# A change to a kernel

A Trainium2 kernel in raw Bass. Each change is traced through the code before it is run; then its result is given, and at the end why.

## The inputs

From the reference program:

~~~python
D_MODEL = 2048
BATCH = 1
SEQ = 256
DEPTH = 1
MIX_WIDTH = D_MODEL
DIFF_WIDTH = MIX_WIDTH // 2
MLA_WIDTH = MIX_WIDTH - DIFF_WIDTH
DIFF_HEAD_DIM = 64
DIFF_V_DIM = 2 * DIFF_HEAD_DIM
DIFF_HEADS = DIFF_WIDTH // DIFF_V_DIM
DIFF_ROT_DIM = DIFF_HEAD_DIM // 4
ROPE_THETA = 500000.0
LAMBDA_INIT_STD = 0.1
MLA_V_DIM = 128
MLA_HEADS = MLA_WIDTH // MLA_V_DIM
MLA_NOPE_DIM = 128
MLA_ROPE_DIM = 64
MLA_ROPE_THETA = 10000.0
Q_LORA_RANK = D_MODEL // 4
KV_LORA_RANK = D_MODEL // 8
D_FF = 4 * D_MODEL
Q_BLOCK = 128
NORM_EPS = 1e-6
N_MOD = 6
DIFF_Q_COLS = DIFF_HEADS * 2 * DIFF_HEAD_DIM
DIFF_K_COLS = DIFF_HEADS * 2 * DIFF_HEAD_DIM
DIFF_V_COLS = DIFF_HEADS * DIFF_V_DIM
IN_COLS = DIFF_Q_COLS + DIFF_K_COLS + DIFF_V_COLS + Q_LORA_RANK + KV_LORA_RANK + MLA_ROPE_DIM
HEAD_DIM = 128
MOBA_HEADS = 8
MOBA_BLOCK = 256
MOBA_TOPK = 3
DSA_HEADS = 8
IDX_HEADS = 16
IDX_DIM = 64
DSA_TOPK_MAX = 256
D_FF_2 = 4 * D_MODEL
ROPE_THETA_2 = 10000.0
Q_CHUNK = 32
RMS_EPS = 1e-6
def setup_inputs(seed=0):
    out = dict(first_inputs(seed))
    for name, value in second_inputs(seed + 1).items():
        if name != "x":
            out[name + "_2"] = value
    return out
def setup_inputs(seed=0):
    import zlib
    import numpy as np
    out = dict(_drawn_inputs(seed))
    spreads = {}
    factors = {'g_norm_mix': 5.476,
     'lambda_q1': 3.966,
     'lambda_k1': 5.527,
     'lambda_q2': 8.0,
     'lambda_k2': 8.0,
     'g_diff_sub': 4.765,
     'g_q_a': 8.0,
     'g_kv_a': 6.742,
     'g_norm_ffn': 2.827,
     'g_pre_mix_2': 2.905,
     'g_post_mix_2': 16.339,
     'g_pre_ffn_2': 49.662,
     'g_post_ffn_2': 89.151}
    for name, (base, spread) in spreads.items():
        noise = np.random.default_rng([zlib.crc32(name.encode()), seed]).standard_normal(out[name].shape)
        drawn = base * np.exp(spread * noise) if base else spread * noise
        out[name] = __import__('jax').numpy.asarray(drawn.astype(out[name].dtype))
    for name, factor in factors.items():
        out[name] = (out[name] * factor).astype(out[name].dtype)
    return out
~~~

## The kernel

This version passes the check below. Parts that the changes do not touch are left out, as marked.

~~~python
from contextlib import ExitStack
import numpy as np
import concourse.bass as bass
from concourse import mybir
ALU = mybir.AluOpType
ACT = mybir.ActivationFunctionType
AX = mybir.AxisListType
F32 = mybir.dt.float32
F32R = mybir.dt.float32r
I32 = mybir.dt.int32
P = 128
D = 2048
S = 256
QT = S // P
KT = D // P
# ... lines 16 to 20 left out
FF = 4 * D
QUARTERS = FF // D
# ... lines 23 to 30 left out
CK = 2
NC = 512
CHUNK = CK * NC
FULL, HALF = KT // CK, KT // CK // 2
# ... lines 35 to 52 left out
    first, chunk, group = {}, 0, 0
    for name, groups, chunks in phases:
        first[name] = (chunk, group)
        chunk, group = chunk + chunks, group + groups
# ... lines 57 to 106 left out
def build(nc, A, out, at):
    first = plan()
# ... lines 109 to 117 left out
    with ctx:
        def sb(name, shape, dt=F32):
            return ctx.enter_context(nc.sbuf_tensor(name, shape, dt))
        def sem(name):
            return ctx.enter_context(nc.semaphore(name))
        xT = sb("xT", [P, KT, S])
        acts = sb("acts", [P, KT, 2 * S], F32R)
# ... lines 125 to 145 left out
        f_acts = sb("f_acts", [P, KT, 2 * S], F32R)
        ps = ctx.enter_context(nc.psum_tensor("ps", [P, 8, 512], F32))
# ... lines 148 to 151 left out
        halves = lambda x: x.rearrange("p (a n) -> p a n", a=2) if len(x.shape) == 2 else x.rearrange("p k (a n) -> p k a n", a=2)
        natural = lambda x: x.rearrange("p (n a) -> p a n", a=2) if len(x.shape) == 2 else x.rearrange("p k (n a) -> p k a n", a=2)
# ... lines 154 to 182 left out
        stat_piece = [sq_sum, cross[:, :, :], sq_piece[0], sq_sum]
# ... lines 184 to 196 left out
        consts_landed, x_landed, out_stored = sem("consts_landed"), sem("x_landed"), sem("out_stored")
        raw_landed = [sem(f"raw_landed{i}") for i in range(RAW)]
        start_landed = [sem(f"start_landed{i}") for i in range(START)]
        ada_landed = [[sem(f"ada_landed{e}{i}") for i in range(ADA)] for e in range(2)]
        gate_landed = [sem(f"gate_landed{i}") for i in range(3)]
        late_landed = [[sem(f"late_landed{e}{i}") for i in range(ADA)] for e in range(2)]
# ... lines 203 to 214 stand in the diff
        scale_tiles = ([ada_ring[u][:, :] for u in range(2)]
                      + [proj[:, 8 + 4 * k:12 + 4 * k, :].rearrange("p t n -> p (t n)") for k in range(4)])
        scale_landed = [sem(f"scale_landed{i}") for i in range(6)]
        pair_landed = [sem(f"pair_landed{i}") for i in range(PAIRS)]
        vecs_turned, vecs_ready, silu_exp = (sem(n) for n in ("vecs_turned", "vecs_ready", "silu_exp"))
        lam_exp_in, lam_exp, lam_row, lam_spread, lam_ready = (sem(n) for n in ("lam_exp_in", "lam_exp", "lam_row", "lam_spread", "lam_ready"))
        pos_ready, pos_spread, pos_copied, pool_step, angle_ready, sin_ready = (
            sem(n) for n in ("pos_ready", "pos_spread", "pos_copied", "pool_step", "angle_ready", "sin_ready"))
        x_turned, x_ready = sem("x_turned"), sem("x_ready")
        dve_link = sem("dve_link")
        sq_ready, sq_added, sum_spread, normed, n_hi, acts_ready = (
            sem(n) for n in ("sq_ready", "sq_added", "sum_spread", "normed", "n_hi", "acts_ready"))
        mean_ready, root_taken = sem("mean_ready"), sem("root_taken")
        rows_block, turned_block, mods_block = sem("rows_block"), sem("turned_block"), sem("mods_block")
        y_cleared = sem("y_cleared")
        stat_copied = sem("stat_copied")
        stat_ready, stat_read, rs_diagonal, rs_spread = (sem(n) for n in ("stat_ready", "stat_read", "rs_diagonal", "rs_spread"))
        x_updated = sem("x_updated")
        shift_step, shift_roped = sem("shift_step"), sem("shift_roped")
        turned, rope_step, roped, scored, masked, row_max, neg_max, exp_done, inv_sum, second_scaled, probs_ready = (
            sem(n) for n in ("turned", "rope_step", "roped", "scored", "masked", "row_max", "neg_max", "exp_done",
                             "inv_sum", "second_scaled", "probs_ready"))
        p_turned, pT_ready, pv_done, o_stored = (sem(n) for n in ("p_turned", "pT_ready", "pv_done", "o_stored"))
        dn_sq, dn_sum, dn_diagonal, dn_spread, dn_normed, dn_hi = (
            sem(n) for n in ("dn_sq", "dn_sum", "dn_diagonal", "dn_spread", "dn_normed", "dn_hi"))
        o_hi, o_split = sem("o_hi"), sem("o_split")
        wi_turned, wi_copied, ix_scored, ix_relu, ix_summed = (
            sem(n) for n in ("wi_turned", "wi_copied", "ix_scored", "ix_relu", "ix_summed"))
        y_turned, y_copied = sem("y_turned"), sem("y_copied")
# ... lines 244 to 255 left out
        half_landed = [sem(f"half_landed{i}") for i in range(RING)]
        half_used = sem("half_used")
# ... lines 258 to 280 left out
        def reach(t):
            return (t + 1) * P
        def step_out(i):
# ... lines 284 to 289 stand in the diff
            return ps[:, b:b + 4, :]
        OUT1 = [(4 * h + q, q, HALF * h + c) for h in range(2) for q in range(4) for c in range(HALF)]
        out1_first = {g: min(p for p, (h, q, c) in enumerate(OUT1) if h == g) for g, q, c in OUT1}
        out1_last = {g: max(p for p, (h, q, c) in enumerate(OUT1) if h == g) for g, q, c in OUT1}
        out1_done = [max(p for p, (h, r, c) in enumerate(OUT1) if r == q) for q in range(4)]
        BATCHES = QT * IDX_HEADS // 4
        def index_batches(g):
            return {} if not 1 <= g <= BATCHES // 2 else {1: 2 * g - 2, 6: 2 * g - 1}
# ... lines 298 to 304 stand in the diff
            count += {"mix": 3}.get(name, 0)
        def pieces_of(name):
            tiles = norm_tiles[name]
            if name == "mix":
                return [(t, t + 2) for t in range(0, KT, 2)]
            if tiles < KT:
                return [(0, tiles)]
            return [(0, 1), (1, 2), (2, 4), (4, 8), (8, 12), (12, 16)]
        norm_tiles = dict(NORMS)
        split0, count = {}, 0
        for name, tiles in NORMS:
            if name in SPLIT_NORMS:
                split0[name] = count
                count += len(pieces_of(name))
# ... lines 319 to 324 stand in the diff
        def _(sp):
            def load(dst, src):
                sp.dma_start(dst, src).then_inc(consts_landed, 16)
            load(consts[:, :], A["consts"])
            for k, rows in enumerate(VEC_ROWS):
# ... lines 330 to 347 left out
            def chunk(n, d, *parts):
                if n >= RAW:
                    sp.wait_ge(lo_ready, n - RAW + 1 + d)
                for dst, src in parts:
                    sp.dma_start(dst, src).then_inc(raw_landed[n % RAW], 16)
# ... lines 353 to 450 left out
            feed_forward("ff1", tiled["w_ff1"], tiled["w_ff2"])
# ... lines 452 to 465 left out
            feed_forward("ff2", tiled["w_ff1_2"], tiled["w_ff2_2"])
# ... lines 467 to 473 left out
        def _(pool):
# ... lines 475 to 517 left out
            for k, inv in enumerate(("inv_m", "inv_d")):
                link(nc.gpsimd.tensor_scalar(ang[0], pos, const(inv), None, ALU.mult))
                for s, lead in enumerate((0.25, 0.0)):
# ... lines 521 to 524 left out
                    src = ang[0]
                    for c in (c1, c2, c3):
                        link(nc.gpsimd.tensor_scalar(ang[2], ang[1], -c, None, ALU.mult))
                        link(nc.gpsimd.tensor_tensor(a, src, ang[2], ALU.add))
                        src = a
# ... lines 530 to 557 left out
        def _(act):
# ... lines 559 to 566 left out
            def group(n, g, per=FULL, d=0, dg=0, kind="plain", up=0, dup=0, tile=None, batches={}, after={}):
                for c in range(per):
                    split_chunk(n + c + SPLIT, d)
                    if c in after:
                        after[c]()
                    if c in batches:
                        index_relu(batches[c])
                if kind == "up":
                    act.wait_ge(acts_ready, split_done["ffn" if up < 4 * QUARTERS else "preffn"])
                    act.wait_ge(weights_used, n + per + d)
                    act.wait_ge(group_out, g + dg)
                    nc.scalar.activation(halves(cross[:, :, :]), natural(wide_banks(g)[:, :, 0:S]), ACT.Copy).then_inc(first_copied, 1)
                    act.wait_ge(squared, up + 1 + dup)
                    nc.scalar.activation(f_acts[:, tile, 0:S], cross[:, :, :], ACT.Copy).then_inc(ff_hi, 1)
                if kind == "gate":
                    act.wait_ge(weights_used, n + per + d)
                    act.wait_ge(group_out, g)
                    nc.scalar.activation(halves(cross[:, :, :]), natural(out_banks(g)), ACT.Exp, scale=-1.0).then_inc(gate_exp, 1)
# ... lines 585 to 591 left out
            def square(name, q, src):
# ... lines 593 to 595 left out
                dst = sq_piece[q % 2] if q else sq_sum
                nc.scalar.activation(dst[:, 0:b - a, :], src[:, a:b, :], ACT.Square).then_inc(sq_ready, 1)
            def loop(phase, pairs, per=FULL, kind="plain"):
                n0, g0 = first[phase]
                with act.Fori(0, pairs) as i:
                    for u in range(2):
                        group(n0 + u * per, g0 + u, per, i * (2 * per), i * 2, kind=kind)
            def piece_square(name, q, src):
# ... lines 604 to 609 stand in the diff
            def warm_root():
                nc.scalar.activation(work[:, 6, 1000:1002], ones[:, 0:2], ACT.Sqrt)
            def squared_groups(phase, name, src, g1=0, warm=False):
                n0, g0 = first[phase]
                for q in range(4):
                    after = {4: warm_root} if warm and q == 2 else {}
# ... lines 616 to 621 stand in the diff
            def root(dst, mean):
                roots[0] += 1
                act.wait_ge(mean_ready, roots[0])
                nc.scalar.activation(dst, mean, ACT.Sqrt).then_inc(root_taken, 1)
            def norm_root():
                root(rstd, rstd2)
            def norm_split(name, tile0=0, shift=None, tmp=norm_tmp):
                for q, (a, b) in enumerate(pieces_of(name)):
                    act.wait_ge(normed, split0[name] + q + 1)
                    if shift is None:
                        nc.scalar.activation(acts[:, tile0 + a:tile0 + b, 0:S], tmp[:, a:b, :], ACT.Copy).then_inc(n_hi, 1)
# ... lines 633 to 756 left out
            def mla_hi(i):
                act.wait_ge(pv_done, KINDS["mla"][0] + i + 1)
                nc.scalar.activation(acts[:, 8 + 4 * i:12 + 4 * i, 0:S], mla_out(i), ACT.Copy).then_inc(o_hi, 1)
# ... lines 760 to 776 left out
            def heads_hi(i):
                act.wait_ge(weights_used, first["moba"][0] - FULL + 2 * i + 2)
                act.wait_ge(o_stored, 4 + i + 1)
                nc.scalar.activation(acts[:, 4 * i:4 * i + 4, 0:S], proj[:, QUERY[i]:QUERY[i] + 4, :], ACT.Copy).then_inc(o_hi, 1)
            def gated_hi(q):
                n0, g0 = first["dsa"]
                act.wait_ge(weights_used, n0 if q < 2 else n0 + 3 * HALF + 2 * (q - 1))
                act.wait_ge(group_out, g0 + q + 1)
                nc.scalar.activation(acts[:, 4 * q:4 * q + 4, 0:S], proj[:, GATE[q]:GATE[q] + 4, :], ACT.Copy).then_inc(o_hi, 1)
            def output_square(q):
                act.wait_ge(group_out, first["out1"][1] + OUT1[out1_done[q]][0] + 1)
                piece_square("ffn", q, xT)
# ... lines 789 to 792 left out
            hooks.update({out1_done[q] + 1: lambda q=q: output_square(q) for q in range(3)})
            hooks[18] = warm_root
            hooks[27] = lambda: copy_sums(4)
            for p in range(len(OUT1)):
# ... lines 797 to 803 stand in the diff
            norm_split("ffn", shift=3)
            def feed_forward(phase, up0, name, src):
                n0, g0 = first[phase]
                def up_groups(n, g, k, dn, dg, dk):
                    with act.Fori(0, 2) as i:
                        for u in range(2):
                            group(n + FULL * u, g + u, FULL, dn + i * (2 * FULL), dg + i * 2, kind="up", up=k + u, dup=dk + i * 2,
# ... lines 811 to 879 left out
        def _(dve):
# ... lines 881 to 893 left out
            def ada(u, n, place, d=0, dcol=None, pairs=0):
# ... lines 895 to 898 left out
                if s < 8:
                    tile = inner_ring[e][u]
                    dve.wait_ge(ada_landed[e][u], 16 * ((n - 5 * KT) // 2 + 1) + pairs * 16)
# ... lines 902 to 912 left out
                V.scalar_tensor_tensor(part, tile[:, :].unsqueeze(1), col, part, ALU.mult, ALU.add).then_inc(ada_used, 1)
# ... lines 914 to 918 left out
            def finish_row(seg):
                dve.wait_ge(seg_reduced, seg - 1)
                b = VEC["b_ada"] + seg * KT
# ... lines 922 to 928 stand in the diff
                        split_chunk(n + c + SPLIT, d)
                    for h in range(c * ada_steps // per, (c + 1) * ada_steps // per):
                        ada(h % ADA, *adas[h // ADA])
                    if middle is not None and c == MIDDLE + 1:
                        middle()
                    if c in after:
# ... lines 935 to 942 stand in the diff
                    split_chunk(n + per - 1 + SPLIT, d)
            def plain(dst):
                def run(left):
                    V.tensor_copy(halves(dst), natural(left)).then_inc(group_out, 1)
                return run
            def values(dst):
                def run(left):
                    V.tensor_copy(halves(dst), natural(left.rearrange("p (t j) n -> p t (j n)", t=QT))).then_inc(group_out, 1)
                return run
            def residual(tiles, gate):
                def run(left):
# ... lines 954 to 959 stand in the diff
                    dve.wait_ge(first_copied, k + 1 + dk)
                    V.tensor_tensor(halves(cross[:, :, :]), halves(cross[:, :, :]), natural(left[:, :, S:2 * S]), ALU.add).then_inc(ff_summed, 1)
                    dve.wait_ge(ff_summed, k + 1 + dk)
                    V.scalar_tensor_tensor(cross[:, :, :], cross[:, :, :], 0.0, cross[:, :, :], ALU.max, ALU.mult).then_inc(squared, 1)
                    dve.wait_ge(ff_hi, k + 1 + dk)
                    V.tensor_tensor(f_acts[:, tile, S:2 * S], cross[:, :, :], f_acts[:, tile, 0:S].bitcast(F32), ALU.subtract)\
                        .then_inc(group_out, 1)
                return run
            def down_wide(tile, k, dk):
                def run(left):
                    V.tensor_tensor(halves(y[:, tile, :]), halves(y[:, tile, :]), natural(left[:, :, 0:S]), ALU.add).then_inc(down_half, 1)
                    dve.wait_ge(down_half, k + 1 + dk)
                    V.tensor_tensor(halves(y[:, tile, :]), halves(y[:, tile, :]), natural(left[:, :, S:2 * S]), ALU.add).then_inc(group_out, 1)
                return run
            def down(tile):
                def run(left):
                    V.tensor_tensor(halves(y[:, tile, :]), halves(y[:, tile, :]), natural(left), ALU.add).then_inc(group_out, 1)
                return run
            def gates(tile, k):
                def run(left):
                    dve.wait_ge(gate_exp, k + 1)
                    V.tensor_scalar(cross[:, :, :], cross[:, :, :], 1.0, None, ALU.add).then_inc(gate_plus, 1)
                    dve.wait_ge(gate_plus, k + 1)
                    V.reciprocal(proj[:, tile, :], cross[:, :, :]).then_inc(group_out, 1)
                return run
            def times_gate(tile):
                def run(left):
                    V.tensor_tensor(halves(proj[:, tile, :]), halves(proj[:, tile, :]), natural(left), ALU.mult).then_inc(group_out, 1)
                return run
            def add_gated(tile, other, k):
                def run(left):
                    dve.wait_ge(group_out, first["dsa"][1] + k)
                    V.tensor_tensor(halves(cross[:, :, :]), halves(proj[:, other, :]), natural(left), ALU.mult).then_inc(gated, 1)
                    dve.wait_ge(gated, k + 1)
                    V.tensor_tensor(proj[:, tile, :], proj[:, tile, :], cross[:, :, :], ALU.add).then_inc(group_out, 1)
# ... lines 995 to 1048 left out
            mod = lambda seg, t: mods[:, seg * KT + t:seg * KT + t + 1]
# ... lines 1050 to 1327 left out
            def heads_low(i):
                dve.wait_ge(o_hi, 2 + i + 1)
                V.tensor_tensor(acts[:, 4 * i:4 * i + 4, S:2 * S], proj[:, QUERY[i]:QUERY[i] + 4, :],
                                acts[:, 4 * i:4 * i + 4, 0:S].bitcast(F32), ALU.subtract).then_inc(o_split, 1)
            def gated_low(q):
                dve.wait_ge(o_hi, 2 + STEPS + q + 1)
                V.tensor_tensor(acts[:, 4 * q:4 * q + 4, S:2 * S], proj[:, GATE[q]:GATE[q] + 4, :],
                                acts[:, 4 * q:4 * q + 4, 0:S].bitcast(F32), ALU.subtract).then_inc(o_split, 1)
# ... lines 1336 to 1351 left out
            for p, (g, q, c) in enumerate(OUT1):
                if p < len(OUT1) - 1:
                    split_chunk(n0 + p + SPLIT)
                if p in hooks:
# ... lines 1356 to 1362 stand in the diff
            dve.wait_ge(stat_ready, stat_at["ffn"] + 1)
            inverse_root(stat_cols[:, 0:QT], 1.0 / D, tok(0), tok(1), tok(2))
            spread_root(tok(0))
            dve.wait_ge(mod_ready, 3)
            dve.wait_ge(rs_spread, 1)
            norm_split("ffn", xT, ffn_scale[0], lambda t: mod(3, t), ps[:, 5, 0:S])
            def up_groups(n, g, k, dn=0, dg=0, dk=0, adas=lambda i, u: ()):
                with dve.Fori(0, 2) as i:
                    for u in range(2):
                        group(n + FULL * u, g + u, FULL, dn + i * (2 * FULL), dg + i * 2, adas=adas(i, u),
                              out=up(bass.ds(i * 8 + 4 * u, 4), k + u, dk + i * 2), wide=True)
            def down_groups(n, g, k, dn, dg, dk, adas):
                with dve.Fori(0, 2) as i:
                    for u in range(2):
                        group(n + FULL * u, g + u, FULL, dn + i * (2 * FULL), dg + i * 2, adas=adas(i, u),
                              out=down_wide(bass.ds(i * 8 + 4 * u, 4), k + u, dk + i * 2), wide=True)
# ... lines 1379 to 1385 stand in the diff
            n0, g0 = first["ff1"]
            with dve.Fori(0, QUARTERS - 1) as q:
                def tiles(k0):
                    return lambda i, u: [(5 * KT + k0 + 2 * u + e, q * 2, q * KT + i * 4, q * KT + i * 4, q * (KT // 2) + i * 2) for e in range(2)]
                up_groups(n0, g0, 0, q * (8 * FULL), q * 8, q * 4, tiles(0))
                down_groups(n0 + 4 * FULL, g0 + 4, 0, q * (8 * FULL), q * 8, q * 4, tiles(8))
            premix = []
# ... lines 1393 to 1410 left out
            e = QUARTERS - 1
            for u in range(4):
                group(n0 + (8 * e + u) * FULL, g0 + 8 * e + u, out=up(slice(4 * u, 4 * u + 4), 4 * e + u, 0), wide=True,
                      after=gate_halves(u, {} if u else {5: middle_segments}))
            def add_partial(q):
# ... lines 1416 to 1422 stand in the diff
            inverse_root(sums[:, :, 0], 1.0 / D, tok(0), tok(1), tok(2))
            link(V.tensor_tensor(tok(4), tok(0), tok(0), ALU.mult))
# ... lines 1425 to 1431 left out
            dve.wait_ge(acts_ready, split_done["premix"])
            dve.wait_ge(rs_spread, 3)
            def final_update(q):
                def run():
                    for t in range(4 * q, 4 * q + 4):
                        last = V.scalar_tensor_tensor(xT[:, t, :], xT[:, t, :], vec("g_final", t), ps[:, 4, 0:S], ALU.mult, ALU.mult)
                    last.then_inc(x_updated, 1)
# ... lines 1439 to 1441 left out
            def index_sum(b):
# ... lines 1443 to 1445 left out
                for j in range(4):
# ... lines 1447 to 1449 left out
                    V.scalar_tensor_tensor(score, index_relued[b % 2][:, j, 0:reach(t)], wi[:, t, h:h + 1], score,
                                           ALU.mult, ALU.add).then_inc(ix_summed, 1)
            def rotated_groups(phase, phase_v, q0, v0, m0, start=None, batches=lambda g: {}, after={}):
# ... lines 1453 to 1457 left out
                for u in range(2):
                    group(n0 + FULL * u, g0 + u, out=values(vtok(v0)[:, :, u * NC:(u + 1) * NC]), batches=batches(4 + u),
                          adas=[(m0 + 4 + 2 * u + k, 2) for k in range(2)],
# ... lines 1461 to 1506 left out
            for q in range(4):
                group(n0 + q * HALF, g0 + q, HALF, out=add_gated(slice(GATE[q], GATE[q] + 4), slice(GATE[4 + q], GATE[4 + q] + 4), q),
                      adas=[(10 * KT + 4 + q, 4, 0)], after={3: lambda q=q: gated_low(q - 1)} if q else {})
            gated_low(3)
# ... lines 1511 to 1517 stand in the diff
                link(last)
            def post(name, bank):
# ... lines 1520 to 1523 left out
                for q in range(4):
                    tile = slice(4 * q, 4 * q + 4)
                    link(V.tensor_tensor(y[:, tile, :], y[:, tile, :], spread(ps[:, bank, 0:S], 4), ALU.mult))
                    V.tensor_tensor(xT[:, tile, :], xT[:, tile, :], y[:, tile, :], ALU.add).then_inc(x_updated, 1)
            post_cols("g_post_mix_2", 8, 3)
            g0 = first["o2"][1]
            def output_after(q):
                hooks = {4: lambda: scale_piece("post", g0 + q - 1, q - 1, 3)} if q else {}
                if q == 3:
# ... lines 1533 to 1539 stand in the diff
            dve.wait_ge(mod_ready, 9)
            scale = scale_cols(4, "g_pre_ffn_2", 10)
            dve.wait_ge(stat_ready, stat_at["preffn"] + 1)
# ... lines 1543 to 1563 left out
            squared_groups("ff2", "postffn", 8 * e + 4, lambda q: (), lambda q: down(slice(4 * q, 4 * q + 4)), down_after)
# ... lines 1565 to 1567 left out
        def _(pe):
# ... lines 1569 to 1575 left out
            def free(g, dg=0):
                if g >= 2:
                    pe.wait_ge(group_out, g - 1 + dg)
            def product(h, l, right, out, start, stop):
                right_hi, right_lo = moved(right[:, 0:S]), moved(right[:, S:2 * S])
# ... lines 1581 to 1586 stand in the diff
                for c in range(FULL):
                    slot = (n + c) % SPLIT
                    pe.wait_ge(lo_ready, n + c + 1 + d)
                    h = hi[slot][:, :].rearrange("p (t n) -> p t n", n=NC)
                    l = lo[slot][:, :].rearrange("p (t n) -> p t n", n=NC)
                    for t in range(CK):
                        k = CK * c + t
                        if fresh and k in fresh:
                            pe.wait_ge(*fresh[k])
                        both = src[:, k, :].rearrange("p (w a n) -> p w n a", w=2, a=2)
                        for j in range(4):
                            js = slice(j * P, (j + 1) * P)
                            M(out[:, j, :], h[:, t, js], both, start=k == 0, stop=False)
                            last = M(out[:, j, 0:S], l[:, t, js], moved(src[:, k, 0:S]), start=False, stop=k == KT - 1)
                    last.then_inc(weights_used, 1)
# ... lines 1602 to 1621 stand in the diff
                    if middle is not None and c == MIDDLE:
                        middle()
                    if c in batches:
                        index_batch(batches[c])
                    if c in after:
                        after[c]()
                    if pairs and n + c in pair_after:
                        pair(pair_after[n + c])
# ... lines 1630 to 1638 left out
            def value_group(n, g, middle=None, batches={}, pairs=False, after={}):
                free(g)
                for c in range(FULL):
# ... lines 1642 to 1648 left out
                    last.then_inc(weights_used, 1)
# ... lines 1650 to 1685 left out
            def spread_sum(name, bank=4):
                tiles = norm_tiles[name]
# ... lines 1688 to 1691 left out
                tiles = min(tiles, 4)
# ... lines 1693 to 1732 left out
            def start_chunk(n):
# ... lines 1734 to 1739 left out
                for t in range(CK):
                    k = 8 * b + CK * c + t
                    for j in range(4):
                        js = slice(j * P, (j + 1) * P)
# ... lines 1744 to 1877 left out
            for c in range(4):
# ... lines 1879 to 1894 left out
                last.then_inc(weights_used, 1)
                if c == 0:
                    head_spread()
                if c == 1:
                    pe.wait_ge(dn_normed, 1)
# ... lines 1900 to 1907 stand in the diff
            def gather_stats(name):
                width = 2 if name == "final" else 1
                pe.wait_ge(stat_copied, stat_at[name] + 1)
# ... lines 1911 to 1937 left out
            def second_scores():
                mla_values(0)
                pe.wait_ge(group_out, first["out1"][1])
# ... lines 1941 to 1945 left out
            pe.wait_ge(group_out, first["kvb"][1] + 2)
# ... lines 1947 to 1954 left out
            for p, (g, q, c) in enumerate(OUT1):
                if p == out1_first[g]:
# ... lines 1957 to 1959 left out
                pe.wait_ge(lo_ready, n0 + p + 1)
                slot = (n0 + p) % SPLIT
# ... lines 1962 to 1971 stand in the diff
                if p in hooks:
                    hooks[p]()
# ... lines 1974 to 1996 left out
            def step_values(i):
                pe.wait_ge(pT_ready, 2 * (STEP0 + i) + 2)
                pe.wait_ge(group_out, first["gates"][1])
# ... lines 2000 to 2030 left out
            def quarter(n0, g0, dq, fresh=None, last=False):
# ... lines 2032 to 2034 left out
                with pe.Fori(0, 2) as i:
                    for u in range(2):
                        wide_group(n0 + (4 + u) * FULL, g0 + 4 + u, dq * (8 * FULL) + i * (2 * FULL), dq * 8 + i * 2, src=f_acts,
                                   fresh={KT - 4: (group_out, dq * 8 + (g0 + 4))} if u == 0 else None)
            def feed_forward(phase, name, after):
# ... lines 2040 to 2044 left out
                if phase == "ff1":
                    def middle_sums():
                        pe.wait_ge(group_out, g0)
# ... lines 2048 to 2052 left out
                        wide_group(n0 + FULL * u, g0 + u, after={} if u else {2: middle_sums, 4: lambda: turn_sums(5), 5: lambda: turn_sums(6, ready=3), 6: lambda: turn_sums(7, ready=3)})
                else:
                    with pe.Fori(0, 2) as i:
# ... lines 2056 to 2062 stand in the diff
            gather_stats("final")
            idle_products(4)
            spread_root(ps[:, 5, 0:S])
# ... lines 2066 to 2079 left out
            def rotated_groups(phase, phase_v, q0, fresh=None, start=None, batches=lambda g: {}, after={}):
                n0, g0 = first[phase]
                for g in range(4):
                    group(n0 + FULL * g, g0 + g, fresh=fresh if g == 0 else None, batches=batches(g), after=after if g == 0 else {},
                          middle=None if g else start)
                n1, g1 = first[phase_v]
# ... lines 2086 to 2093 left out
            def start_index():
                pe.wait_ge(group_out, first["ki2"][1] + 1)
# ... lines 2096 to 2106 left out
            idle_turns()
            loop("moba", 2, HALF, fresh={0: (o_split, 4), 4: (o_split, 5)})
            loop("dsa", 2, HALF, 8, fresh={0: (o_split, 6), 4: (o_split, 7)})
# ... lines 2110 to 2116 stand in the diff
            idle_products(2, 2)
            spread_root(ps[:, 5, 0:S])
            sum_rows(10, 2)
            for q in range(4):
                idle_products(1, 2)
                piece_stats("preffn", q)
# ... lines 2123 to 2128 left out
            def last_sum():
                pe.wait_ge(group_out, first["ff2"][1] + 8 * QUARTERS - 4)
# ... lines 2131 to 2161 left out
~~~

## The check

Each version is built for the chip and then run in the instruction-level simulator with its race detector on. The run must end, and the outputs must be finite and agree with the reference within bounds. A version can fail by a data race, a semaphore race, a deadlock, NaN or inf, wrong values, a read of memory that it has not written, or a refusal by the build. The simulator fills memory that was never written with NaN and refuses most reads of bytes that still belong to an earlier tile. The race detector takes semaphore waits and drains, with what follows from them, as order. Queue order serves between TensorE's matmuls and transposes, except in the row-tile case below; on another engine it does not order a compute instruction's write after an earlier compute instruction's read, whatever the distance. It also counts as data races, when nothing orders them, two engines on one PSUM bank and 32-partition quadrant, reads included; two matmuls from different row tiles of one tiling mode into one bank and quadrant; and two Pool instructions in which different Q7 cores both read or both write the same 16 partitions, the cores being counted from each operand's start partition. A wait on an engine's compute instruction covers its earlier compute instructions. Most reads of SBUF or PSUM bytes last written under another tensor's name are refused, padding included.

## Change 1, to the kernel above

~~~diff
--- before.py
+++ after.py
@@ -203,12 +203,13 @@
         hi_ready, lo_ready, weights_used = sem("hi_ready"), sem("lo_ready"), sem("weights_used")
         group_out = sem("group_out")
         squared, ff_hi, gate_exp, gate_plus, gated = (sem(n) for n in ("squared", "ff_hi", "gate_exp", "gate_plus", "gated"))
+        tile_done, tile_out, tile_squared = (sem(n) for n in ("tile_done", "tile_out", "tile_squared"))
         first_copied, ff_summed, down_half = (sem(n) for n in ("first_copied", "ff_summed", "down_half"))
         ada_used, acc_cleared, seg_reduced, mod_ready = (sem(n) for n in ("ada_used", "acc_cleared", "seg_reduced", "mod_ready"))
         wide_ready, rows_summed, rows_copied = sem("wide_ready"), sem("rows_summed"), sem("rows_copied")
         SUMMED = {seg: k + 1 for k, seg in enumerate((4, 5, 6, 7, 8, 9, 10, 11))}
         SUM_BANK = {4: 5, 5: 4, 6: 5, 7: 6, 8: 6, 9: 4, 10: 6, 11: 4}
-        TURN_BANK = {4: 7, 5: 7, 6: 4, 7: 5, 8: 7, 9: 4, 10: 7, 11: 7}
+        TURN_BANK = {4: 5, 5: 7, 6: 4, 7: 5, 8: 7, 9: 4, 10: 7, 11: 7}
         SUM_ROWS = {4: proj[:, 8:10, :], 8: proj[:, 48:50, :], 9: work[:, 0, 0:NC], 10: work[:, 0, 0:NC], 11: work[:, 2, 0:NC]}
         SUM_ROWS.update({5 + k: proj[:, 48 + 2 * k:50 + 2 * k, :] for k in range(3)})
         SUM_ROWS = {seg: v if seg in (9, 10, 11) else v.rearrange("p a n -> p (a n)") for seg, v in SUM_ROWS.items()}
@@ -284,6 +285,8 @@
             return step_banks(i, 0).rearrange("p b (j n) -> p (b j) n", n=S)
         def out_banks(g, tiles=4):
             return ps[:, 2 * (g % 2):2 * (g % 2) + 2, :].rearrange("p b (j n) -> p (b j) n", n=S)[:, 0:tiles, :]
+        def tile_banks(g):
+            return [ps[:, b, 0:S] for b in (2 * (g % 2), 2 * (g % 2) + 1, 6, 7)]
         def wide_banks(g):
             base = "ff1" if g < first["qk2a"][1] else "ff2"
             b = 4 * ((g - first[base][1]) % 2)
@@ -298,7 +301,7 @@
         piece0, count = {}, 0
         for name, tiles in NORMS:
             piece0[name] = count
-            count += 0 if name == "premix" else -(-tiles // 4)
+            count += 0 if name == "premix" else 3 if name in ("ffn", "final", "post") else -(-tiles // 4)
         adds0, count = {}, 0
         for name, tiles in NORMS:
             adds0[name] = count
@@ -319,6 +322,7 @@
         split_done = {name: k + len(pieces_of(name)) for name, k in split0.items()}
         stat_at = {name: k for k, name in enumerate(("ffn", "final", "post", "preffn", "postffn"))}
         stat0 = {name: 4 * k for name, k in stat_at.items()}
+        ends_at = {name: k for k, name in enumerate(("ffn", "final", "post"))}
         norm_at = {name: i for i, (name, _) in enumerate(NORMS)}
         block = ctx.enter_context(nc.Block())
         @block.sync
@@ -604,6 +608,11 @@
                 if q == 3:
                     act.wait_ge(stat_read, stat0[name] + 1)
                 nc.scalar.activation(stat_piece[q], src[:, 4 * q:4 * q + 4, :], ACT.Square).then_inc(sq_ready, 1)
+            def tile_squares(name, src, g):
+                act.wait_ge(stat_read, stat0[name] + 1)
+                for j in range(4):
+                    act.wait_ge(tile_out, 3 * ends_at[name] + j + 1) if j < 3 else act.wait_ge(group_out, g + 1)
+                    nc.scalar.activation(stat_piece[3][:, j, :], src[:, 12 + j, :], ACT.Square).then_inc(tile_squared, 1)
             def copy_stats(name):
                 act.wait_ge(stat_read, stat0[name] + 4)
                 nc.scalar.activation(stat_rows, ps[:, 4, 0:S], ACT.Copy).then_inc(stat_copied, 1)
@@ -616,6 +625,9 @@
                     if phase == "ff2" and q == 0:
                         after = {4: lambda: copy_sums(11)}
                     group(n0 + FULL * (g1 + q), g0 + g1 + q, after=after)
+                    if q == 3 and name in ends_at:
+                        tile_squares(name, src, g0 + g1 + q)
+                        continue
                     act.wait_ge(group_out, g0 + g1 + q + 1)
                     piece_square(name, q, src)
             roots = [0]
@@ -797,7 +809,7 @@
                 split_chunk(first["out1"][0] + p + SPLIT)
                 if p in hooks:
                     hooks[p]()
-            output_square(3)
+            tile_squares("ffn", xT, first["out1"][1] + OUT1[out1_done[3]][0])
             copy_stats("ffn")
             root(tok(0), tok(1))
             act.wait_ge(mod_ready, 3)
@@ -922,7 +934,7 @@
                 V.tensor_tensor(mods[:, seg * KT:(seg + 1) * KT].rearrange("p (j c) -> p j c", c=4),
                                 ps[:, TURN_BANK.get(seg, 7), :].rearrange("p (c j n) -> p n j c", c=4, j=4)[:, 0],
                                 vecs[:, b:b + KT].rearrange("p (j c) -> p j c", c=4), ALU.add).then_inc(mod_ready, 1)
-            def group(n, g, per=FULL, d=0, dg=0, tiles=4, adas=(), out=None, middle=None, batches={}, after={}, out_first=False, middle_out=None, wide=False):
+            def group(n, g, per=FULL, d=0, dg=0, tiles=4, adas=(), out=None, middle=None, batches={}, after={}, out_first=False, middle_out=None, wide=False, by_tile=False):
                 ada_steps = ADA * len(adas)
                 for c in range(per):
                     if not (c == per - 1 and (out_first or middle_out)):
@@ -935,8 +947,9 @@
                         after[c]()
                     if c - 1 in batches:
                         index_sum(batches[c - 1])
-                dve.wait_ge(weights_used, n + per + d)
-                out(wide_banks(g) if wide else out_banks(g, tiles))
+                if not by_tile:
+                    dve.wait_ge(weights_used, n + per + d)
+                out(tile_banks(g) if by_tile else wide_banks(g) if wide else out_banks(g, tiles))
                 if middle_out:
                     middle_out()
                 if out_first or middle_out:
@@ -954,6 +967,22 @@
                     for j, tile in enumerate(tiles):
                         last = V.scalar_tensor_tensor(halves(xT[:, tile, :]), natural(left[:, j, :]), mod(gate, tile), halves(xT[:, tile, :]), ALU.mult, ALU.add)
                     last.then_inc(group_out, 1)
+                return run
+            def tile_ready(name, j, n):
+                dve.wait_ge(tile_done, 3 * ends_at[name] + j + 1) if j < 3 else dve.wait_ge(weights_used, n)
+            def residual_by_tile(name, gate, n):
+                def run(left):
+                    for j in range(4):
+                        x = halves(xT[:, 12 + j, :])
+                        tile_ready(name, j, n)
+                        V.scalar_tensor_tensor(x, natural(left[j]), mod(gate, 12 + j), x, ALU.mult, ALU.add)\
+                            .then_inc(tile_out if j < 3 else group_out, 1)
+                return run
+            def plain_by_tile(name, dst, n):
+                def run(left):
+                    for j in range(4):
+                        tile_ready(name, j, n)
+                        V.tensor_copy(halves(dst[:, j, :]), natural(left[j])).then_inc(tile_out if j < 3 else group_out, 1)
                 return run
             def up(tile, k, dk):
                 def run(left):
@@ -1356,7 +1385,9 @@
                     hooks[p]()
                 if p + 6 < 2 * KT:
                     scale_ada(p + 6)
-                if p == out1_last[g]:
+                if p == len(OUT1) - 1:
+                    residual_by_tile("ffn", 2, n0 + p + 1)(tile_banks(g0 + g))
+                elif p == out1_last[g]:
                     dve.wait_ge(weights_used, n0 + p + 1)
                     residual(range(4 * q, 4 * q + 4), 2)(out_banks(g0 + g))
             split_chunk(n0 + len(OUT1) - 1 + SPLIT)
@@ -1379,7 +1410,8 @@
             def squared_groups(phase, name, g1, adas, out, after=lambda q: {}):
                 n0, g0 = first[phase]
                 for q in range(4):
-                    group(n0 + FULL * (g1 + q), g0 + g1 + q, adas=adas(q), out=out(q), after=after(q), out_first=q == 3)
+                    group(n0 + FULL * (g1 + q), g0 + g1 + q, adas=adas(q), out=out(q), after=after(q), out_first=q == 3,
+                          by_tile=q == 3 and name in ends_at)
             dve.wait_ge(acts_ready, split_done["ffn"])
             dve.wait_ge(acc_cleared, 3)
             dve.wait_ge(y_cleared, 1)
@@ -1416,7 +1448,7 @@
                 for t in range(4 * q, 4 * q + 4):
                     last = V.scalar_tensor_tensor(xT[:, t, :], y[:, t, :], mod(5, t), xT[:, t, :], ALU.mult, ALU.add)
                 link(last)
-            squared_groups("ff1", "final", 8 * e + 4, lambda q: (), lambda q: residual(range(4 * q, 4 * q + 4), 5),
+            squared_groups("ff1", "final", 8 * e + 4, lambda q: (), lambda q: residual(range(4 * q, 4 * q + 4), 5) if q < 3 else residual_by_tile("final", 5, n0 + 8 * FULL * QUARTERS),
                            lambda q: gate_halves(4 + q, {5: lambda: add_partial(q)}))
             dve.wait_ge(stat_ready, stat_at["final"] + 1)
             sums = stat_cols.rearrange("p (t a) -> p t a", a=2)
@@ -1511,7 +1543,10 @@
             def post_cols(g, seg, k):
                 link(V.tensor_tensor(cols[:, k, :], mods[:, seg * KT:(seg + 1) * KT], vecs[:, VEC[g]:VEC[g] + KT], ALU.mult))
             def scale_piece(name, g, q, k):
-                dve.wait_ge(sq_ready, piece0[name] + q + 1)
+                if q == 3 and name in ends_at:
+                    dve.wait_ge(tile_squared, 4 * ends_at[name] + 4)
+                else:
+                    dve.wait_ge(sq_ready, piece0[name] + q + 1)
                 dve.wait_ge(group_out, g + 1)
                 for t in range(4 * q, 4 * q + 4):
                     last = V.tensor_scalar(y[:, t, :], y[:, t, :], cols[:, k, t:t + 1], None, ALU.mult)
@@ -1533,7 +1568,7 @@
                     hooks.update({1: lambda: ada(0, 11 * KT - 1, 4), 3: lambda: ada(1, 11 * KT - 1, 4)})
                 return hooks
             squared_groups("o2", "post", 0, lambda q: [(10 * KT + 8 + (0, 3, 5)[q] + k, 4, 0) for k in range((3, 2, 2)[q])] if q < 3 else (),
-                           lambda q: plain(y[:, 4 * q:4 * q + 4, :]), output_after)
+                           lambda q: plain(y[:, 4 * q:4 * q + 4, :]) if q < 3 else plain_by_tile("post", y[:, 12:16, :], first["ff2"][0]), output_after)
             scale_piece("post", g0 + 3, 3, 3)
             post("post", 5)
             finish_row(10)
@@ -1581,6 +1616,13 @@
                 M(out, h, right_hi, start=start, stop=False)
                 M(out, h, right_lo, start=False, stop=False)
                 return M(out, l, right_hi, start=False, stop=stop)
+            def last_products(h, l, right, j, out):
+                for t in range(CK):
+                    js = slice(j * P, (j + 1) * P)
+                    last = product(h[:, t, js], l[:, t, js], right(t), out, False, t == CK - 1)
+                if j < 3:
+                    last.then_inc(tile_done, 1)
+                return last
             def wide_group(n, g, d=0, dg=0, src=acts, fresh=None, after={}):
                 free(g, dg)
                 out = wide_banks(g)
@@ -1602,20 +1644,27 @@
                     if c in after:
                         after[c]()
             def group(n, g, per=FULL, d=0, dg=0, src=acts, tile0=0, width=NC, places=(0, 1, 2, 3), fresh=None, middle=None, batches={},
-                      pairs=False, after={}):
+                      pairs=False, after={}, by_tile=False):
                 free(g, dg)
+                tiles = tile_banks(g) if by_tile else None
                 out = out_banks(g)
                 for c in range(per):
                     slot = (n + c) % SPLIT
                     pe.wait_ge(lo_ready, n + c + 1 + d)
                     h = hi[slot][:, 0:CK * width].rearrange("p (t n) -> p t n", n=width)
                     l = lo[slot][:, 0:CK * width].rearrange("p (t n) -> p t n", n=width)
-                    for t in range(CK):
+                    if by_tile and c == per - 1:
+                        for j in range(4):
+                            last = last_products(h, l, lambda t: src[:, tile0 + CK * c + t, :], j, tiles[j])
+                    for t in range(0 if by_tile and c == per - 1 else CK):
                         k = CK * c + t
                         if fresh and k in fresh:
                             pe.wait_ge(*fresh[k])
                         for j, at in enumerate(places):
                             js = slice(j * P, min((j + 1) * P, width))
+                            if by_tile:
+                                last = product(h[:, t, js], l[:, t, js], src[:, tile0 + k, :], tiles[j], k == 0, False)
+                                continue
                             last = product(h[:, t, js], l[:, t, js], src[:, tile0 + k, :], out[0:js.stop - js.start, at, :],
                                            k == 0 and at % 2 == 0, k == CK * per - 1 and (at % 2 == 1 or at + 1 not in places))
                     last.then_inc(weights_used, 1)
@@ -1900,8 +1949,12 @@
                     turn("turn64", proj[:, QR:QR + 4, :], g0 - 1)
             MLA0 = 2 * KINDS["mla"][0]
             def piece_stats(name, q):
-                pe.wait_ge(sq_ready, piece0[name] + q + 1)
+                by_tile = q == 3 and name in ends_at
+                if not by_tile:
+                    pe.wait_ge(sq_ready, piece0[name] + q + 1)
                 for j in range(4):
+                    if by_tile:
+                        pe.wait_ge(tile_squared, 4 * ends_at[name] + j + 1)
                     left = pair_wide[:, 4 * q + j, :] if name == "final" else ones[:, 0:32]
                     last = M(ps[32 * j:32 * j + 32, 4, 0:S], left, stat_piece[q][:, j, :], start=q == 0, stop=q == 3)
                 last.then_inc(stat_read, 1)
@@ -1962,10 +2015,16 @@
                 h = hi[slot][:, :].rearrange("p (t n) -> p t n", n=NC)
                 l = lo[slot][:, :].rearrange("p (t n) -> p t n", n=NC)
                 out = out_banks(g0 + g)
-                for t in range(CK):
+                if p == len(OUT1) - 1:
+                    for j in range(4):
+                        last = last_products(h, l, lambda t: acts[:, CK * c + t, :], j, tile_banks(g0 + g)[j])
+                for t in range(0 if p == len(OUT1) - 1 else CK):
                     k = CK * c + t
                     for j in range(4):
                         js = slice(j * P, (j + 1) * P)
+                        if g == OUT1[-1][0]:
+                            last = product(h[:, t, js], l[:, t, js], acts[:, k, :], tile_banks(g0 + g)[j], p == out1_first[g] and t == 0, False)
+                            continue
                         last = product(h[:, t, js], l[:, t, js], acts[:, k, :], out[:, j, :], p == out1_first[g] and t == 0 and j % 2 == 0,
                                        p == out1_last[g] and t == CK - 1 and j % 2 == 1)
                 last.then_inc(weights_used, 1)
@@ -2056,7 +2115,8 @@
                         for u in range(2):
                             wide_group(n0 + FULL * u, g0 + u, i * (2 * FULL), i * 2)
                 for q in range(4):
-                    group(n0 + (4 + q) * FULL, g0 + 4 + q, src=f_acts, fresh={KT - 4: (group_out, g0 + 4)} if q == 0 else None, after=after(q))
+                    group(n0 + (4 + q) * FULL, g0 + 4 + q, src=f_acts, fresh={KT - 4: (group_out, g0 + 4)} if q == 0 else None, after=after(q),
+                          by_tile=q == 3 and phase == "ff1")
             feed_forward("ff1", "ffn", lambda q: {4: lambda: piece_stats("final", q - 1)} if q else {})
             idle_products(5)
             piece_stats("final", 3)
@@ -2110,7 +2170,7 @@
             n0, g0 = first["o2"]
             for q in range(4):
                 group(n0 + FULL * q, g0 + q, fresh={4 * b: (o_split, 8 + b) for b in range(4)} if q == 0 else None,
-                      after={4: lambda: piece_stats("post", q - 1)} if q else {})
+                      after={4: lambda: piece_stats("post", q - 1)} if q else {}, by_tile=q == 3)
             idle_products(3, 2)
             piece_stats("post", 3)
             gather_stats("post")
~~~

### Trace

1. The hunks in order.
- New semaphores `tile_done`, `tile_out`, `tile_squared`; `TURN_BANK[4]` moves from bank 7 to bank 5.
- `tile_banks(g)`: four views `ps[:, b, 0:S]`, banks `2*(g%2)`, `2*(g%2)+1`, 6, 7.
- `piece0` counts 3 for "ffn", "final", "post"; `ends_at` gives them 0, 1, 2.
- ScalarE: `tile_squares` squares tiles 12..15 one at a time into `stat_piece[3][:, j, :]`, replacing the fourth `piece_square` (and `output_square(3)`).
- VectorE: `group` gains `by_tile` and drops its `weights_used` wait; `tile_ready`, `residual_by_tile`, `plain_by_tile` read `tile_banks`; `scale_piece` waits on `tile_squared` for q = 3.
- TensorE: `last_products` orders the last chunk tile by tile; `group`, the OUT1 loop, ff1's last down group and o2's last group write `tile_banks`; `piece_stats` waits per tile.

2. Semaphore counts. TensorE raises `tile_done` for j = 0, 1, 2 in each of three groups: 1..3, 4..6, 7..9. `tile_ready` waits `3 * ends_at[name] + j + 1`, the same values. For j = 3, `last_products` attaches nothing, and the caller's `last.then_inc(weights_used, 1)` lands on that matmul, so no instruction carries two increments. VectorE raises `tile_out` nine times and `group_out` once per group, as before; ScalarE's waits match. `tile_squared` runs 1..4, 5..8, 9..12 against `4 * ends_at[name] + j + 1`; `scale_piece("post", g0 + 3, 3, 3)` waits 12. Each semaphore has a single incrementing engine.

3. The j = 3 waits on `weights_used`. "ffn": `n0 + p + 1` with p = 31, the old value. "final": the old wait was `n + per`, with n = n0 + FULL*(8e + 4 + 3), e = 3, that is n0 + 8*31 + 8 = n0 + 256; the new `n0 + 8 * FULL * QUARTERS` is n0 + 256, provided `n0` is still `first["ff1"][0]` there (lines 1393 to 1410 are left out; the printed use `n0 + (8 * e + u) * FULL` agrees). "post": `first["ff2"][0]` equals o2's first chunk + 32 only if ff2 follows o2 in `phases`, which is left out; TensorE's printed order has o2 followed by the preffn statistics and ff2.

4. `sq_ready`. Three increments vanish, one each for "ffn", "final", "post", and `piece0` drops from 4 to 3 for those names. "preffn" and "postffn" are not in `ends_at` and keep four. The counts stay aligned.

5. Accumulation flags. In `group`, each tile starts at `k == 0` in its own bank, and `stop` falls on `t == CK - 1` of the last chunk. In OUT1, `OUT1[-1] = (7, 3, 7)`; group 7 occupies p = 28..31; all four tiles start at p = 28, t = 0. Every start clears a bank that holds one tile only. Groups sharing a `q` across the two halves each add through `residual`, unchanged, except group 7, which adds through `residual_by_tile`. Values hold, if nobody else writes those banks.

6. Does VectorE's early read collide with TensorE's remaining writes? Tile j is read after `tile_done` for j, while TensorE writes tiles j+1.., which lie in other banks. The Trainium skill, "PSUM — Partial Sum Buffer", makes the collision a matter of bank and quadrant and states that matmuls complete in program order. Separate banks close this.

7. `stat_piece[3]` is `sq_sum`, shared with piece 0. `act.wait_ge(stat_read, stat0[name] + 1)` is kept in `tile_squares`, so TensorE has read piece 0. The reads of `xT[:, 12 + j]` or `y` follow `tile_out`/`group_out`. For "post", the scaling of `y[:, 12:16]` waits `tile_squared` 12. For "final", the update of `xT` follows `rs_spread`, after the statistics. Ordered throughout.

8. Banks 6 and 7 in OUT1, written from p = 28. Segment 4 is summed in `SUM_BANK[4] = 5`, copied by `hooks[27] = lambda: copy_sums(4)`, and formerly turned into bank 7; it now turns into bank 5, which removes the clash with tile 3. Does the turn overwrite bank 5 before ScalarE copies it out? The turn consumes the copied rows `SUM_ROWS[4]`, so it must wait for the copy; segment 9 already has sum and turn both in bank 4 through the same functions, whose bodies are left out.

9. Bank 5 has a second user in this phase: `norm_split("ffn", xT, ffn_scale[0], lambda t: mod(3, t), ps[:, 5, 0:S])` reads the root that TensorE spreads into bank 5. That matmul must follow `finish_row(4)`'s read of `ps[:, TURN_BANK.get(seg, 7), :]`. TensorE's spread waits on VectorE's `spread_root(tok(0))`, which is issued after the OUT1 loop. If `finish_row(4)` is a hook in that loop, the wait covers the earlier read, by the rule of the check. The printed `dve.wait_ge(mod_ready, 3)` stands after `spread_root`, with no `finish_row` between, so all three rows were issued earlier. That `finish_row(4)` is among them is likely but its call is left out.

10. Earlier users of banks 6 and 7 before p = 28 (attention steps, turns of other segments into the default bank 7) are left out. `free(g)` for group 7 waits `group_out >= g - 1`, a VectorE increment at p = 23's residual, covering VectorE reads issued before it. ScalarE reads reach TensorE through `o_hi`, `o_split` and the chunk chain. A turn of segment 2 or 3 into bank 7 late in OUT1 would clash; the printed lines show none.

11. Later writers of banks 6 and 7 after OUT1: `middle_sums` waits `group_out >= g0`, which comes after tile 3's read and covers tiles 0..2. `wide_banks` index 1 (banks 4..7) waits `free(g0 + 1)`, the value of tile 3's read. The first wide group (banks 0..3) needs fresh activations, which follow the statistics and so the residual.

12. ff1's last down group, g0 + 31. The preceding up group g0 + 27 uses wide banks 4..7; `free` waits `group_out >= g0 + 30`, past its last read. Afterwards `idle_products(5)` runs before `piece_stats("final", 3)`, while VectorE may still read bank 7. Its target bank is left out. The o2 calls read `idle_products(3, 2)`; if the second argument is a bank, bank 2 may be one of the group's banks; the waits inside are not visible. This suspicion stays open.

13. o2's last group: `SUM_BANK[10] = 6`, `TURN_BANK[10] = 7`. `sum_rows(10, 2)` comes after `gather_stats("post")`, hence after `tile_squared` 12 and `group_out` for tile 3. Segment 8 (banks 6, 7) is consumed before `post_cols("g_post_mix_2", 8, 3)`, ahead of o2 on VectorE, so `free` covers it.

14. Deadlock: `out_first` puts VectorE's tile reads before `split_chunk(n + per - 1 + SPLIT)`; the last chunk was split earlier, so TensorE proceeds. Operands stay legal: one PSUM input each, SBUF inputs on all 128 partitions.

15. Weighing. No printed line yields a fault; counts, flags and banks agree. The residual risks are a bank conflict from `idle_products` or from left-out users of banks 5, 6, 7. The riskiest new access is VectorE reading `left[j]` during TensorE's last chunk, closed by `dve.wait_ge(tile_done, 3 * ends_at[name] + j + 1)` with one bank per tile. The version should pass.

Verdict before the run: it passes the check (chance of passing: 66 in 100).

### Result

The version passed the check.

## Why change 1 passed

A near version failed with a data race:

~~~text
PsumBankConflict: PSUM bank conflict (core 0): DVE READ(ps) and the earlier PE WRITE(ps) both use PSUM bank 2, partitions 0-31, and nothing orders them: the earlier instruction is PE instruction #2827 and engine DVE is only synchronized with PE instructions through #2821.
Prior Instruction I-11743 :  PE Matmult out=[dt.float32@ps_set+1280:[[4096, 128], [1, 256]]] in=[dt.float32r@acts_set+7680:[[8192, 128], [1, 128], [128, 2]], dt.float32r@lo3_set+640:[[1024, 128], [1, 128]]] start_tensor_calc=False stop_tensor_calc=True tile_size=(128, 128) tile_position=(0, 0)  update:S[tile_done]++1
[cut]
~~~

From that version to this one (the hunks that bear on the fault; one other is left out):

~~~diff
--- before.py
+++ after.py
@@ -286,4 +286,6 @@
         def out_banks(g, tiles=4):
             return ps[:, 2 * (g % 2):2 * (g % 2) + 2, :].rearrange("p b (j n) -> p (b j) n", n=S)[:, 0:tiles, :]
+        def tile_banks(g):
+            return [ps[:, b, 0:S] for b in (2 * (g % 2), 2 * (g % 2) + 1, 6, 7)]
         def wide_banks(g):
             base = "ff1" if g < first["qk2a"][1] else "ff2"
@@ -948,5 +950,5 @@
                 if not by_tile:
                     dve.wait_ge(weights_used, n + per + d)
-                out(wide_banks(g) if wide else out_banks(g, tiles))
+                out(tile_banks(g) if by_tile else wide_banks(g) if wide else out_banks(g, tiles))
                 if middle_out:
                     middle_out()
@@ -974,5 +976,5 @@
                         x = halves(xT[:, 12 + j, :])
                         tile_ready(name, j, n)
-                        V.scalar_tensor_tensor(x, natural(left[:, j, :]), mod(gate, 12 + j), x, ALU.mult, ALU.add)\
+                        V.scalar_tensor_tensor(x, natural(left[j]), mod(gate, 12 + j), x, ALU.mult, ALU.add)\
                             .then_inc(tile_out if j < 3 else group_out, 1)
                 return run
@@ -981,5 +983,5 @@
                     for j in range(4):
                         tile_ready(name, j, n)
-                        V.tensor_copy(halves(dst[:, j, :]), natural(left[:, j, :])).then_inc(tile_out if j < 3 else group_out, 1)
+                        V.tensor_copy(halves(dst[:, j, :]), natural(left[j])).then_inc(tile_out if j < 3 else group_out, 1)
                 return run
             def up(tile, k, dk):
@@ -1385,5 +1387,5 @@
                     scale_ada(p + 6)
                 if p == len(OUT1) - 1:
-                    residual_by_tile("ffn", 2, n0 + p + 1)(out_banks(g0 + g))
+                    residual_by_tile("ffn", 2, n0 + p + 1)(tile_banks(g0 + g))
                 elif p == out1_last[g]:
                     dve.wait_ge(weights_used, n0 + p + 1)
@@ -1618,5 +1620,5 @@
                 for t in range(CK):
                     js = slice(j * P, (j + 1) * P)
-                    last = product(h[:, t, js], l[:, t, js], right(t), out[:, j, :], False, t == CK - 1 and j % 2 == 1)
+                    last = product(h[:, t, js], l[:, t, js], right(t), out, False, t == CK - 1)
                 if j < 3:
                     last.then_inc(tile_done, 1)
@@ -1645,4 +1647,5 @@
                       pairs=False, after={}, by_tile=False):
                 free(g, dg)
+                tiles = tile_banks(g) if by_tile else None
                 out = out_banks(g)
                 for c in range(per):
@@ -1653,5 +1656,5 @@
                     if by_tile and c == per - 1:
                         for j in range(4):
-                            last = last_products(h, l, lambda t: src[:, tile0 + CK * c + t, :], j, out)
+                            last = last_products(h, l, lambda t: src[:, tile0 + CK * c + t, :], j, tiles[j])
                     for t in range(0 if by_tile and c == per - 1 else CK):
                         k = CK * c + t
@@ -1660,4 +1663,7 @@
                         for j, at in enumerate(places):
                             js = slice(j * P, min((j + 1) * P, width))
+                            if by_tile:
+                                last = product(h[:, t, js], l[:, t, js], src[:, tile0 + k, :], tiles[j], k == 0, False)
+                                continue
                             last = product(h[:, t, js], l[:, t, js], src[:, tile0 + k, :], out[0:js.stop - js.start, at, :],
                                            k == 0 and at % 2 == 0, k == CK * per - 1 and (at % 2 == 1 or at + 1 not in places))
@@ -2012,9 +2018,12 @@
                 if p == len(OUT1) - 1:
                     for j in range(4):
-                        last = last_products(h, l, lambda t: acts[:, CK * c + t, :], j, out)
+                        last = last_products(h, l, lambda t: acts[:, CK * c + t, :], j, tile_banks(g0 + g)[j])
                 for t in range(0 if p == len(OUT1) - 1 else CK):
                     k = CK * c + t
                     for j in range(4):
                         js = slice(j * P, (j + 1) * P)
+                        if g == OUT1[-1][0]:
+                            last = product(h[:, t, js], l[:, t, js], acts[:, k, :], tile_banks(g0 + g)[j], p == out1_first[g] and t == 0, False)
+                            continue
                         last = product(h[:, t, js], l[:, t, js], acts[:, k, :], out[:, j, :], p == out1_first[g] and t == 0 and j % 2 == 0,
                                        p == out1_last[g] and t == CK - 1 and j % 2 == 1)
~~~

The easiest place to break is VectorE reading tile j of a `by_tile` group while TensorE still writes tile j+1. `tile_ready` waits only on `tile_done` for tile j, so safety rests on `tile_banks`: `[ps[:, b, 0:S] for b in (2 * (g % 2), 2 * (g % 2) + 1, 6, 7)]` gives each tile its own bank. The rule is in the check and in the Trainium skill, "PSUM — Partial Sum Buffer": two engines on one bank and quadrant collide even at different columns, so the guard is by bank, not by address.

The near version read `left[:, j, :]` from `out_banks`, which packs two tiles of S = 256 columns into each 512-column bank. Its message shows the unordered matmul at offset 1280 = 2 × 512 + 256, the second half of bank 2, carrying `tile_done`: tile 1. VectorE was synchronized through #2821, and #2827 is 6 later: CK = 2 times 3 matmuls per `product`, one tile. So the read was tile 0, likely in `residual_by_tile("ffn", ...)`. In the starting kernel `out_banks` was safe because `dve.wait_ge(weights_used, n0 + p + 1)` covered the whole group. With one tile per bank, every tile needs its own start, which `k == 0` and `p == out1_first[g] and t == 0` supply. A chip run: not run.

The trace in hindsight. Step 6 decided it: it asked whether VectorE's early read meets TensorE's remaining writes and closed with one bank per tile, the exact fault of the near version. Step 5 covered the per-tile start flags; its counts (group 7 at p = 28..31, n0 + 256 in step 3) recount correctly. Steps 3 ("post" value), 8, 9, 10, 12 and 13 rested on left-out lines: the order of `phases`, the turn and copy bodies, the place of `finish_row(4)`, the banks of `idle_products`. The pass settles those doubts for the simulator: no conflict on banks 5, 6, 7 or from `idle_products`.

To carry over. When a change lets VectorE read part of a matmul group before the group ends, work out the PSUM bank of each part and check that no later matmul of the group writes the bank being read. Then check the other users of any bank newly taken and that each bank's first matmul carries the start flag.
